# A change to a kernel

A Trainium2 kernel in Tile. Each change is traced through the code before it is run; then its result is given, and at the end why.

## The inputs

From the reference program:

~~~python
D_MODEL = 1024
BATCH = 1
SEQ = 1024
DEPTH = 1
MEM_LEN = 256
CHUNK = 128
SG_GROUPS = 8
SG_GROUP_DIM = 64
SG_WIDTH = SG_GROUPS * SG_GROUP_DIM
MLA_HEADS = 8
MLA_NOPE = 64
MLA_ROPE = 32
MLA_V = 64
MLA_QK = MLA_NOPE + MLA_ROPE
MLA_Q_RANK = 384
MLA_KV_RANK = 256
MLA_WIDTH = MLA_HEADS * MLA_V
MEM_HEADS = 4
MEM_HEAD_DIM = 128
MEM_WIDTH = MEM_HEADS * MEM_HEAD_DIM
N_BRANCH = 3
D_FF = 2816
ROPE_BASE = 10000.0
EPS = 1e-6
Q_BLOCK = 128
NEG = -1e30
COL_U = 0
COL_V = COL_U + SG_WIDTH
COL_CQ = COL_V + SG_WIDTH
COL_CKV = COL_CQ + MLA_Q_RANK
COL_KR = COL_CKV + MLA_KV_RANK
COL_QM = COL_KR + MLA_ROPE
COL_GATE = COL_QM + MEM_WIDTH
IN_COLS = COL_GATE + N_BRANCH * D_MODEL
kernel_name = "hybrid_gated_sgu_mla_memxattn_macaron"
_drawn_inputs = setup_inputs
def setup_inputs(seed: int = 0) -> dict:
    key = jax.random.key(seed)
    ks = iter(jax.random.split(key, 40))
    def nrm(shape, scale):
        return jax.random.normal(next(ks), shape, jnp.float32) * scale
    def gain(n):
        return 1.0 + nrm((DEPTH, n), 0.05)
    L = DEPTH
    d = D_MODEL
    x = nrm((BATCH, SEQ, d), 1.0)
    mem = nrm((BATCH, MEM_LEN, d), 1.0)
    offset = jax.random.randint(next(ks), (BATCH, 1), 0, 1024, dtype=jnp.int32)
    positions = offset + jnp.arange(SEQ, dtype=jnp.int32)[None, :]
    return {
        "x": x,
        "mem": mem,
        "positions": positions,
        "ffn1_norm": gain(d),
        "ffn1_w_gu": nrm((L, d, 2 * D_FF), d ** -0.5),
        "ffn1_w_down": nrm((L, D_FF, d), D_FF ** -0.5),
        "mix_norm": gain(d),
        "w_in": nrm((L, d, IN_COLS), d ** -0.5),
        "b_gate": nrm((L, N_BRANCH * d), 0.02),
        "sg_ln_g": gain(SG_WIDTH),
        "sg_ln_b": nrm((L, SG_WIDTH), 0.02),
        "sg_w": nrm((L, SG_GROUPS, CHUNK, CHUNK), 0.5 * CHUNK ** -0.5),
        "sg_b": 1.0 + nrm((L, SG_GROUPS, CHUNK), 0.1),
        "mla_cq_norm": gain(MLA_Q_RANK),
        "mla_w_uq": nrm((L, MLA_Q_RANK, MLA_HEADS * MLA_QK), MLA_Q_RANK ** -0.5),
        "mla_ckv_norm": gain(MLA_KV_RANK),
        "mla_w_ukv": nrm((L, MLA_KV_RANK, MLA_HEADS * (MLA_NOPE + MLA_V)), MLA_KV_RANK ** -0.5),
        "mla_q_norm": gain(MLA_QK),
        "mla_k_norm": gain(MLA_QK),
        "mem_norm": gain(d),
        "mem_w_kv": nrm((L, d, 2 * MEM_WIDTH), d ** -0.5),
        "mem_q_norm": gain(MEM_HEAD_DIM),
        "mem_k_norm": gain(MEM_HEAD_DIM),
        "w_branch_a": nrm((L, SG_WIDTH, d), SG_WIDTH ** -0.5),
        "w_branch_b": nrm((L, MLA_WIDTH, d), MLA_WIDTH ** -0.5),
        "w_branch_c": nrm((L, MEM_WIDTH, d), MEM_WIDTH ** -0.5),
        "w_out": nrm((L, d, d), d ** -0.5),
        "ffn2_norm": gain(d),
        "ffn2_w_gu": nrm((L, d, 2 * D_FF), d ** -0.5),
        "ffn2_w_down": nrm((L, D_FF, d), D_FF ** -0.5),
    }
def setup_inputs(seed=0):
    import zlib
    import numpy as np
    out = dict(_drawn_inputs(seed))
    spreads = {}
    factors = {'ffn1_norm': 2.752,
     'b_gate': 8.0,
     'sg_ln_g': 53.845,
     'sg_ln_b': 200.0,
     'mla_cq_norm': 8.0,
     'mla_ckv_norm': 8.0,
     'mla_q_norm': 8.0,
     'mla_k_norm': 8.0,
     'mem_norm': 8.0,
     'mem_q_norm': 8.0,
     'mem_k_norm': 8.0,
     'ffn2_norm': 3.354,
     'sg_b': 8.0}
    for name, (base, spread) in spreads.items():
        noise = np.random.default_rng([zlib.crc32(name.encode()), seed]).standard_normal(out[name].shape)
        drawn = base * np.exp(spread * noise) if base else spread * noise
        out[name] = __import__('jax').numpy.asarray(drawn.astype(out[name].dtype))
    for name, factor in factors.items():
        out[name] = (out[name] * factor).astype(out[name].dtype)
    return out
~~~

## The kernel

This version passes the check below. Parts that the changes do not touch are left out, as marked.

~~~python
from contextlib import ExitStack, nullcontext
import concourse.bass as bass
import concourse.tile as tile
from concourse import mybir
from concourse._compat import with_exitstack
from concourse.masks import make_identity
F32 = mybir.dt.float32
F32R = mybir.dt.float32r
BF16 = mybir.dt.bfloat16
I32 = mybir.dt.int32
ACT = mybir.ActivationFunctionType
ALU = mybir.AluOpType
AXX = mybir.AxisListType.X
P = 128
D = 1024
S = 1024
DT = D // P
NT = S // P
F = 2816
FT = F // P
SGW = 512
# ... lines 22 to 25 left out
QK = NOPE + ROPE
VD = 64
QR = 384
KVR = 256
MH = 4
MD = 128
ML = 256
EPS = 1e-6
# ... lines 34 to 40 stand in the diff
        self.tc, self.nc, self.a, self.out, self.last = tc, tc.nc, a, out, None
        pool = lambda name, bufs=1, **k: ctx.enter_context(tc.tile_pool(name=name, bufs=bufs, **k))
        self.const = pool("const")
        self.small = pool("small", 4)
        self.hp = pool("hp", 16)
        self.xp = pool("xp", 10)
        self.wp = pool("wp")
        self.tp = pool("tp")
        self.ps = pool("ps", 1, space=bass.MemoryType.PSUM)
        self.dram = pool("dram", 1, space=bass.MemoryType.DRAM)
    def h4(self, dt=F32):
        return self.hp.tile([P, 2, 512], dt, name="h4", tag="h", bufs=16)
    def hrows(self):
        t = [[self.h4(F32R) for _ in range(2)] for _ in range(DT // 2)]
        return [tuple(x[:, d % 2] for x in t[d // 2]) for d in range(DT)]
    def x4(self, dt=F32):
        return self.xp.tile([P, 2, 512], dt, name="x4", tag="x", bufs=10)
    def split_pair(self, room=None):
        return tuple((room or self.x4)(F32R).rearrange("p a w -> p (a w)") for _ in range(2))
    def raw(self):
        return self.wp.tile([P, D], F32, name="raw", tag="raw", bufs=3)
    def wide(self, tag):
        return self.wp.tile([P, D], F32R, name=tag, tag=tag, bufs=5)
    def row(self):
        return self.tp.tile([P, 512], F32, name="t", tag="t", bufs=6)
    def fetch(self, src, rooms=()):
        n, width = src.shape[1:]
        per, rooms = D // width, list(rooms)
        for k0 in range(0, n, per):
            m = min(per, n - k0)
            raw = rooms.pop(0)().rearrange("p a w -> p (a w)") if rooms else self.raw()
            raw = raw[:, :m * width]
            self.nc.sync.dma_start(raw, src[:, k0:k0 + m, :].rearrange("p k w -> p (k w)"))
            yield m, width, raw
    def load(self, src, tiles=None, **kw):
        return self.convert(self.fetch(src), tiles, **kw)
    def convert(self, fetched, tiles=None, pool=()):
        out, at = [], 0
        for m, width, raw in fetched:
            hi, lo = tiles() if tiles else (self.wide("whi"), self.wide("wlo"))
# ... lines 81 to 86 left out
    def mm(self):
        return self.pm.tile([P, 2, 512], F32, name="mm", tag="mm", bufs=2)
# ... lines 89 to 92 left out
    def bank(self):
        return self.ps.tile([P, 512], F32, name="bank", tag="b", bufs=4)
    def split(self, hi, lo, src, eng=None):
        self.nc.scalar.copy(hi, src)
        return (eng or self.nc.vector).tensor_tensor(lo, src, hi.bitcast(F32), op=ALU.subtract)
# ... lines 98 to 100 left out
    def split_gain(self, hi, lo, src, g):
        self.nc.scalar.activation(hi, src, ACT.Copy, scale=g)
        self.nc.vector.scalar_tensor_tensor(
            lo, in0=src, scalar=g, in1=hi.bitcast(F32), op0=ALU.mult, op1=ALU.subtract
# ... lines 105 to 109 left out
        self.last = mmul(out, s[1], m[0], start=False, stop=last, **kw)
# ... lines 111 to 144 left out
    def stat(self, nm, n):
        return self.small.tile([P, n], F32, name=nm, tag=nm)
# ... lines 147 to 150 left out
    def constants(self):
        nc, const = self.nc, self.const
        self.ident = const.tile([P, P], F32, name="ident")
# ... lines 154 to 156 left out
        warm = const.tile([P, 1], F32, name="warm")
# ... lines 158 to 160 left out
        for _ in range(9):
# ... lines 162 to 174 left out
    def late_constants(self):
        nc, a, const = self.nc, self.a, self.const
        def load(name, shape):
            t = const.tile(shape, F32, name="c_" + name)
            nc.sync.dma_start(t, a[name])
            return t
        self.b_gate = load("b_gate", [P, 3 * DT])
        self.g_mix, self.g_ffn2, self.g_mem = (load(n + "_norm", [P, DT]) for n in ("mix", "ffn2", "mem"))
        self.g_cq = load("mla_cq_norm", [P, QR // P])
        self.sg_b = load("sg_b", [P, SGG])
# ... lines 185 to 207 left out
    def rope_tables(self, rope_g, pos_i, inv):
# ... lines 209 to 241 left out
        for key, unit in (("h", 2**22), ("m", 2**11), ("i", 1)):
            c = Fraction(unit) / (2 * pi)
            c -= round(c)
            hi = Fraction(round(c * 2**12), 2**12)
# ... lines 246 to 301 left out
    def token_sums(self, acc, late=False, bank=None):
# ... lines 303 to 311 left out
    def norm_scale(self, r, late=False, bank=None):
        n = r.shape[-1]
        b = (bank or self.bank)()
        for t in range(n):
            i = self.nc.tensor.transpose(
                b[:, t * P:(t + 1) * P], r[:, t:t + 1].to_broadcast([P, P]), self.ident)
            if late and t == 0:
                self.after(i, self.last)
        self.final = i
        return b[:, :n * P]
# ... lines 322 to 326 left out
    def norm_put(self, hi, lo, x, g, scale):
        self.nc.vector.scalar_tensor_tensor(x, in0=x, scalar=g, in1=scale, op0=ALU.mult, op1=ALU.mult)
        self.split(hi, lo, x)
# ... lines 330 to 333 left out
    def to_feature(self, dst, srcs, gain=None):
        nc = self.nc
        b = self.bank()
        m = srcs[0].shape[-1]
        for k, s in enumerate(srcs):
            nc.tensor.transpose(b[:m, k * P:(k + 1) * P], s, self.ident)
        v = b[:m, :len(srcs) * P]
        if gain is None:
            self.split(dst[0], dst[1], v)
        else:
            self.split_gain(dst[0], dst[1], v, gain)
    def latent(self, h):
# ... lines 346 to 352 left out
        def c_q(hf):
            acc, cols = None, slice(hf * 512, hf * 512 + 512)
# ... lines 355 to 363 left out
        with tc.tile_pool(name="lat", bufs=1) as p:
            wkv = self.load(
# ... lines 366 to 396 left out
    def qkv(self, cq, ckv, krr, krs, eps):
# ... lines 398 to 401 left out
        T = 2
# ... lines 403 to 456 left out
    def branches(self, br, yt, sink):
        nc, a, w = self.nc, self.a, {}
        steps = [(dt, hf) for hf in range(2) for dt in range(3)]
        steps += [(dt, hf) for dt in range(3, DT) for hf in range(2)]
        def weights(d):
            if d not in w:
                x = self.load(a["w_branch"][br, d // 2])
                w[d // 2 * 2], w[d // 2 * 2 + 1] = x[:4], x[4:]
        weights(0)
        yield
        for n, (dt, hf) in enumerate(steps):
            for d, _ in steps[n:n + 2]:
                weights(d)
            sig = self.row()
            nc.sync.dma_start(sig, self.sig[br * DT + dt][:, hf])
            b = self.bank()
            self.branch(b, w[dt], yt, hf)
            sink(dt, hf, sig, b)
            yield
    def branch_pairs(self, br, yt, more, room, steps, sink):
        nc, a, w, t = self.nc, self.a, {}, {}
        for dt, hf in steps:
            if dt not in w:
                x = self.load(a["w_branch"][br, dt // 2])
                w[dt], w[dt + 1] = x[:4], x[4:]
            if dt not in t:
                t[dt] = [x() for x in ((self.x4, room) if room else (self.x4,) if dt % 2 == 0 else ())]
                for x, src in zip(t[dt], (self.sig[br * DT + dt], more[dt])):
                    nc.sync.dma_start(x, src)
            x = [x[:, hf] for x in t[dt]]
            for src in (self.sig[br * DT + dt], more[dt])[len(x):]:
                x.append(self.row())
                nc.sync.dma_start(x[-1], src[:, hf])
            sig, m = x
            b = self.bank()
            self.branch(b, w[dt], yt, hf)
            nc.vector.tensor_tensor(sig, sig, b, op=ALU.mult)
            nc.gpsimd.tensor_tensor(sig, sig, m, op=ALU.add)
            sink(dt, hf, t[dt][0] if room else sig)
    def branch(self, ps, wb, yt, hf):
        for j in range(4):
            self.mm3(ps, wb[j], tuple(x[:, hf * 512:hf * 512 + 512] for x in yt[j]), j == 0, j == 3)
    def gelu_rows(self, dst, h, w, pairs):
        gelu = lambda d, x: self.nc.scalar.activation(d, x, ACT.Gelu)
        ps = [self.mm() for _ in range(2)] if pairs else [self.bank() for _ in range(4)]
        for d in range(DT):
            for i in range(4):
# ... lines 504 to 510 stand in the diff
        if True:
            ln_g = self.bcast_row(p, "ln_g", a["sg_ln_g"], SGW)
            ln_b = self.bcast_row(p, "ln_b", a["sg_ln_b"], SGW)
            ws = self.raw().rearrange("p (g t) -> p g t", g=SGG)
            nc.sync.dma_start(ws, a["sg_w"])
            nc.gpsimd.affine_select(
                out=ws, in_=ws, compare_op=ALU.is_ge, fill=0.0, base=0,
                pattern=[[0, SGG], [1, P]], channel_multiplier=-1,
            )
# ... lines 520 to 535 stand in the diff
                    r = self.rms(mv[:, :, 1], 2, 1)
                    for k in range(2):
                        nc.vector.scalar_tensor_tensor(
                            v[:, k], in0=v[:, k], scalar=mv[:, k, 0:1], in1=ln_g, op0=ALU.subtract, op1=ALU.mult)
# ... lines 540 to 572 stand in the diff
    def head_norm(self, x, ps):
        nc = self.nc
        nh = 2 * MH
        ss = self.stat("hn_ss", nh)
        for k in range(2):
            sq = self.row()
            nc.scalar.activation(sq, ps[k], ACT.Square)
            nc.scalar.copy(x[:, k].rearrange("p h d -> p (h d)"), ps[k])
            nc.vector.tensor_reduce(
                ss[:, k * MH:(k + 1) * MH], sq.rearrange("p (h d) -> p h d", d=MD), axis=AXX, op=ALU.add)
# ... lines 583 to 585 left out
    def squares(self, srcs):
        nc = self.nc
        ts = [self.wide(n).bitcast(F32) for n in ("whi", "wlo")]
        for t, src in zip(ts, srcs):
            for rows, x in src:
                nc.sync.dma_start(t[rows].rearrange("p (a w) -> p a w", a=x.shape[1]), x)
        yield
        for t in ts:
# ... lines 594 to 599 stand in the diff
        v, row = self.nc.vector, self.row()
        v.tensor_tensor(row, t[:, :512], t[:, 512:], op=ALU.add)
        v.tensor_tensor(row[:, :ML], row[:, :ML], row[:, ML:], op=ALU.add)
        self.m_r = self.const.tile([P, ML // P], F32, name="m_r")
        v.tensor_copy(self.m_r, self.rms(self.token_sums(row[:, :ML]), ML // P, D))
    def query_squares(self, z, pair):
        half = lambda o: slice(o * P // 2, (o + 1) * P // 2)
        return self.squares([[(half(o), z[ZQ + 2 * pair + o][half(n)]) for o in range(2)] for n in range(2)])
    def query_roots(self, pair, t):
        nc = self.nc
        b = self.bank()[:, :NT * 2]
        for n in range(NT):
            nc.tensor.matmul(b[:, 2 * n:2 * n + 2], t[:, n * P:(n + 1) * P], self.pick, start=True, stop=True)
        if pair == 0:
            self.mq_r, self.mq_nr = (
                self.const.tile([P, NT * MH], F32, name=n).rearrange("p (t h) -> p t h", h=MH) for n in ("mq_r", "mq_nr"))
        c = slice(2 * pair, 2 * pair + 2)
        nc.vector.tensor_copy(self.mq_r[:, :, c], self.rms(b, NT * 2, MD).rearrange("p (t h) -> p t h", h=2))
        nc.gpsimd.tensor_scalar(self.mq_nr[:, :, c], self.mq_r[:, :, c], -1.0, None, op0=ALU.mult)
# ... lines 619 to 634 stand in the diff
        def product(w):
            ps = self.mm()
            for d in range(DT):
                for i in range(2):
# ... lines 639 to 647 stand in the diff
        for hh in range(0, MH, 2):
            self.to_feature(
                tuple(t[:, hh:hh + 2].rearrange("p h m -> p (h m)") for t in kt),
                [x[:, t, hh + k] for k in range(2) for t in range(2)], self.mk_g,
            )
        self.split(vv[0], vv[1], ps)
        return kt, vv
    def mem_queries(self, pair, rooms):
        out = []
        for o in range(2):
            qs = next(rooms)
            for t, src in zip(qs, self.mq[2 * pair + o]):
                self.nc.sync.dma_start(t.bitcast(F32), src)
            out.append(qs)
        return out
    def mem_attention(self, qt, rooms, kt, vv, filler):
# ... lines 664 to 666 left out
        def scores(i, k):
            t = 2 * i + k
            sc = self.mm().rearrange("p a (b m) -> p (a b) m", b=2)
            for hh in range(MH):
                self.mm3(
                    sc[:, hh], tuple(x[:, t * P:(t + 1) * P] for x in qt[hh]), tuple(x[:, hh] for x in kt),
                    True, True)
            mx = self.stat("m_mx", MH)
            nc.vector.tensor_reduce(mx, sc, axis=AXX, op=ALU.min)
            nc.vector.tensor_tensor(mx, mx, r[:, t], op=ALU.mult)
            pr = rooms[t % len(rooms)]
            sm = self.stat("m_sm", MH)
            for hh in range(MH):
                nc.scalar.activation(
                    pr[:, hh], sc[:, hh], ACT.Exp, bias=mx[:, hh:hh + 1], scale=nr[:, t, hh:hh + 1],
                    accum_out=sm[:, hh:hh + 1])
            rs = self.stat("m_rs", MH)
            nc.vector.reciprocal(rs, sm)
            nc.gpsimd.tensor_tensor(pr, pr, rs.unsqueeze(2).to_broadcast([P, MH, ML]), op=ALU.mult)
            st[i, k] = pr
        def turn(i, k):
            if k == 0:
                st[i] = [tuple(self.wide(n).rearrange("p (h q) -> p h q", h=MH) for n in ("whi", "wlo")) for _ in range(2)]
            pr = st.pop((i, k))
            for m in range(2):
                self.to_feature4(
                    tuple(t[:, :, k * P:(k + 1) * P] for t in st[i][m]),
                    [pr[:, hh, m * P:(m + 1) * P] for hh in range(MH)])
        def value(i):
            pt = st.pop(i)
            for pair in range(MH // 2):
                o = self.bank().rearrange("p (b q) -> p b q", b=2)
                for hh in (2 * pair, 2 * pair + 1):
                    for m in range(2):
                        s = tuple(t[:, m, hh * MD:(hh + 1) * MD] for t in vv)
                        self.mm3(o[:, hh % 2], s, tuple(t[:, hh] for t in pt[m]), m == 0, m == 1)
                for hh in (2 * pair, 2 * pair + 1):
                    self.split(*(t[:, 2 * i * P:2 * (i + 1) * P] for t in yt[hh]), o[:, hh % 2])
        S, T, V = scores, turn, value
# ... lines 706 to 714 stand in the diff
        return yt
    def to_feature4(self, dst, srcs):
        b = self.bank().rearrange("p (c t) -> p c t", c=4)
        for k, s in enumerate(srcs):
            self.nc.tensor.transpose(b[:, k], s, self.ident)
        self.split(dst[0], dst[1], b)
    def attention(self):
        nc, tc = self.nc, self.tc
        scale = QK ** -0.5
        vv = [self.h4(F32R).rearrange("p a (x s d) -> p (a x) s d", s=2, d=VD) for _ in range(NT)]
        for i in range(0, NT, 2):
            raw = self.raw().rearrange("p (t d) -> p t d", t=2)
            nc.sync.dma_start(raw, self.vd[:, i:i + 2])
            for t in range(2):
                v = vv[i + t]
                for o in range(2):
                    src = raw[:, t].rearrange("p (x o d) -> p x o d", o=2, d=VD)[:, :, o]
                    d = v.rearrange("p (x o) s d -> p x o s d", o=2)[:, :, o]
                    self.split(d[:, :, o], d[:, :, 1 - o], src)
        yt, st, qkt, pair, ysum, inv = [], {}, {}, {}, {}, {}
        with tc.tile_pool(name="att", bufs=1) as p:
            self.causal_mask(p)
            gq = self.stat("a_gq", 1)
            nc.gpsimd.tensor_scalar(gq[:QK], self.g_ev["q"], -scale, None, op0=ALU.mult)
            gain = {"q": gq[:QK], "k": self.g_ev["k"]}
            def prepare(h):
                if h % 2 == 0:
# ... lines 742 to 744 left out
                    yt.append(self.split_pair())
                qkt[h] = [tuple(x[:QK] for x in self.split_pair(self.h4)) for _ in range(2)]
                for i in range(0, NT, 4):
                    for n, dst in (("k", qkt[h][1]), ("q", qkt[h][0])):
                        yield
                        self.to_feature(
                            tuple(x[:, i * P:(i + 4) * P] for x in dst),
# ... lines 752 to 781 left out
            def turn(h, j):
                prs, out = st[h, j], []
                for c in range(j + 1):
                    if c % 2 == 0:
                        hi, lo = (self.wide(n).rearrange("p (c q) -> p c q", c=2) for n in ("whi", "wlo"))
                    b = self.bank()
                    order = (2 * c + 1, 2 * c)
                    for s, kk in enumerate(order):
                        for t in range(2):
                            if kk <= 2 * j + t:
                                at = (2 * s + t) * P
                                nc.tensor.transpose(b[:, at:at + P], prs[t][:, kk * P:(kk + 1) * P], self.ident)
                    dst = hi[:, c % 2], lo[:, c % 2]
# ... lines 795 to 801 left out
            def value(h, j):
# ... lines 803 to 816 left out
                if h % 2 and j % 2:
# ... lines 818 to 830 left out
                    cols = slice((j - 1) * 2 * P, (j + 1) * 2 * P)
# ... lines 832 to 849 left out
    def mixer(self, norm):
# ... lines 851 to 856 left out
        pairs = lambda n: [tuple(x[:, i] for x in norm.op[n][p]) for p in range(2) for i in range(2)]
# ... lines 858 to 870 left out
        first = [(d, f) for f in range(2) for d in range(4)]
# ... lines 872 to 877 left out
    def project(self, merged, norm, sink):
        nc, a = self.nc, self.a
        tasks = []
        for half in range(2):
            for c in range(DT):
                w = self.load(a["w_out"][c])
                b = self.bank()
                for k in range(DT):
                    self.mm3(b, w[k], merged[half][k], k == 0, k == DT - 1)
# ... lines 887 to 889 left out
                sink(half, c)
                if tasks:
                    tasks.pop(0)()
            tasks = norm.first() if half == 0 else tasks
        for t in tasks:
            t()
    def store(self, rows, half, c):
        cols = slice(half * 512, half * 512 + 512)
        n = 1 if half == 1 and c >= DT - 2 else 2
        if n == 1 or c % 2:
            self.nc.sync.dma_start(
                self.out[c - n + 1:c + 1, :, cols].rearrange("c p t -> p c t"),
                rows.t[half, c // 2][:, c % 2 - n + 1:c % 2 + 1])
    def run(self):
        nc, tc, a = self.nc, self.tc, self.a
        x1d, x2d = (self.dram.tile([2, DT // 2, P, 2, 512], F32, name=n) for n in ("x1d", "x2d"))
        def from_input(rows, half, p):
            cols = slice(half * 512, half * 512 + 512)
            nc.sync.dma_start(
                rows.take(half, p), a["x"][2 * p:2 * p + 2, :, cols].rearrange("c p t -> p c t"))
        def keep(dst, rows, half, c):
            if c % 2:
                nc.sync.dma_start(dst[half, c // 2], rows.t[half, c // 2])
        with tc.tile_pool(name="f1", bufs=1) as fp, self.banks("f1ps") as self.pm:
            self.constants()
            g_ffn1 = self.const.tile([P, DT], F32, name="g_ffn1")
            norm = OpNorm(self, Rows(self), lambda: g_ffn1, True)
            ffn = SwiGLU(self, a["ffn1_w_gu"], a["ffn1_w_down"], fp, norm, 1)
# ... lines 918 to 924 stand in the diff
            norm = OpNorm(self, rows, lambda: self.g_mix)
            gates = Gates(self, a["w_gate"], fp, norm)
            r0 = self.const.tile([P, 4], F32, name="r0")
            def sink(half, c):
                add = norm.square(half, c)
                keep(x1d, rows, half, c)
# ... lines 931 to 934 left out
            def turn():
                norm.turn(0)
                scale = self.row()
                nc.scalar.copy(scale, norm.s[0])
                norm.s[0] = scale
            do = lambda f, *x: lambda: f(*x)
            E = mybir.EngineType
            with tc.manual_schedule(engines={E.PE, E.SP, E.DVE, E.Activation}):
                ffn.down(
                    rows, lambda half, p: from_input(rows, half, p), sink,
                    {(5, 2): [do(norm.tokens, 0), root], (5, 3): [turn]},
                    {(1, 0): [do(gates.first, 0)], (1, 4): [do(gates.sums, 0)],
                     (5, 3): [do(norm.high, 0), do(norm.low, 0)], (5, 4): [do(norm.apart, 0), do(gates.first, 1)],
                     (5, 5): [do(norm.high, 1)], (6, 0): [do(norm.low, 1)], (6, 1): [do(norm.apart, 1)],
                     (6, 4): [do(gates.turned, 0), do(gates.sums, 1)]},
                    late)
                gates.units(
                    (0, 1), {0: gates.w0[0], 1: {}}, ([(1, "t")], [(0, "a")]),
                    [lambda: None, do(gates.fetch, 2, [self.x4, gates.w4])], third=(2, [self.x4, gates.w4], ()))
# ... lines 954 to 957 left out
        with tc.tile_pool(name="f2", bufs=1) as fp, self.banks("f2ps") as self.pm:
            rows = Rows(self)
            for half in range(2):
                for p in range(DT // 2):
                    nc.sync.dma_start(rows.take(half, p), x1d[half, p])
            norm = OpNorm(self, rows, lambda: self.g_ffn2)
            ffn = SwiGLU(self, a["ffn2_w_gu"], a["ffn2_w_down"], fp, norm, 2)
# ... lines 965 to 979 left out
class Rows:
    def __init__(self, k):
        self.k, self.t = k, {}
    def take(self, half, p):
        self.t[half, p] = t = self.k.x4()
        return t
    def __call__(self, half, c):
        return self.t[half, c // 2][:, c % 2]
class OpNorm:
    def __init__(self, k, rows, gain, scaled=False):
        self.k, self.x, self.t, self.gain, self.scaled = k, rows, rows, gain, scaled
        self.acc, self.r, self.s, self.op, self.rows = {}, {}, {}, {}, {}
# ... lines 992 to 1008 left out
    def sums(self, half):
# ... lines 1010 to 1024 left out
    def put(self, name, p, src, room=None):
        self.put_later(name, p, src, room)()
    def put_later(self, name, p, src, room=None):
        k = self.k
        hi, lo = ((room or k.h4)(F32R) for _ in range(2))
        self.op.setdefault(name, {})[p] = (hi, lo)
        return k.split_later(hi, lo, src)
    def first(self):
        return [lambda: self.sums(0), lambda: self.turn(0), lambda: self.part(0), lambda: self.part(1)]
    def high(self, p):
        self.rows[p] = [self.norm(0, 2 + p)]
    def low(self, p):
        b12 = self.norm(0, p)
        self.k.nc.vector.tensor_tensor(b12, self.rows[p][0], b12, op=ALU.subtract)
# ... lines 1039 to 1058 left out
class Seven:
    def __init__(self, k, w, pool, norm):
        self.k, self.nc, self.norm, self.w, self.pool = k, k.nc, norm, w, pool
        self.quad, self.made, self.mark, self.extra = {}, {}, None, []
# ... lines 1063 to 1066 left out
    def fetch(self, f, rooms=None):
# ... lines 1068 to 1071 left out
    def sums(self, f, rooms=None, order="3241"):
        for _ in self.sum_steps(f, rooms, order):
            pass
    def sum_steps(self, f, rooms=None, order="3241"):
# ... lines 1076 to 1087 left out
    def weights(self, f, part):
        d, low = self.weights_later(f, part)
        low()
        return d
    def weights_later(self, f, part):
        k, q = self.k, self.quad[f]
        src, names = {
            "a": (q[0], ("a11", "a12")), "s": (q[2:3], ("s2", "s1")), "t": (q[3:], ("s3", "s4")),
            "l": (q[1][:, :1], ("a22",))}[part]
        src, n = src[0] if part in "st" else src, len(names)
        hi, lo = (k.wide(x).rearrange("p (a w) -> p a w", a=2)[:, :n] for x in ("whi", "wlo"))
        return {x: (hi[:, i], lo[:, i]) for i, x in enumerate(names)}, k.split_later(hi, lo, src)
    def product(self, out, w, name, op, first=True, js=range(4)):
        for j in js:
            m = tuple(x[:, j % 2] for x in self.norm.op[op][j // 2])
            s = tuple(x[:, j * P:(j + 1) * P] for x in w[name])
            self.k.mm3(out, s, m, first and j == 0, j == 3, skip_group_check=True)
# ... lines 1105 to 1107 left out
        for _ in self.unit_steps(f):
            pass
    def unit_steps(self, f, after=False):
# ... lines 1111 to 1151 left out
    def units(self, fs, w=(), fill=((), ()), asides=(), turn=6, third=None, count=3):
# ... lines 1153 to 1182 left out
        def put(name, src, room=None):
# ... lines 1184 to 1213 left out
        f3, rooms, amid = third
# ... lines 1215 to 1237 left out
        for _ in range(3):
# ... lines 1239 to 1241 left out
        for _ in steps:
# ... lines 1243 to 1245 left out
        then.append(self.emit(g, 0, 0, p1[g], x[g], p1[g]))
        steps = self.unit_steps(f3, True)
        next(steps)
# ... lines 1249 to 1252 left out
        next(steps)
        self.emit(g, 1, 1, v1[g], y[g])
        next(steps)
# ... lines 1256 to 1259 left out
        for _ in steps:
            pass
class Gates(Seven):
    def __init__(self, k, w, pool, norm):
        super().__init__(k, w, pool, norm)
        self.z = [k.dram.tile([P, 2, 512], F32, name=f"gate{i}") for i in range(ZB)]
        self.q = k.dram.tile([MH, 2, P, S], F32, name="mq")
        self.o, self.w0, self.later = {}, {}, []
    def first(self, f):
        x4, w4, raw = self.k.x4, self.w4, self.raw
        self.fetch(f, ([raw, raw, raw, x4], [w4, w4, x4, x4])[f])
    def turned(self, f):
        self.w0[f] = self.weights(f, "t")
    def emit(self, f, i, half, row, ps, into=None):
        k, n = self.k, 2 * f + i
        if n not in self.o:
            self.o[n] = [(self.w4 if n == 3 else self.raw)(), 0]
        o = self.o[n]
        d = o[0][:, half]
        if row is not None:
            self.add(d, row, ps)
# ... lines 1281 to 1293 stand in the diff
        qs = k.wide("whi"), k.wide("wlo")
        k.split_gain(*qs, t.rearrange("p a w -> p (a w)"), k.gq_m)
        for x, q in zip(qs, self.q[head]):
# ... lines 1297 to 1311 stand in the diff
                        self.nc.sync.dma_start(norm.t.t[0, p], x1d[0, p])
                    norm.s[0] = k.norm_scale(r0)
                    for p in range(2):
                        norm.norm(0, p)
                self.extra += self.later[:1] + [lambda x=x: got.append(next(x)) for x in jobs.get(n, ())]
                del self.later[:1]
                steps = self.unit_steps(f)
                next(steps)
                if n in sums:
                    sums[n](got.pop())
                for _ in steps:
# ... lines 1323 to 1325 left out
class SwiGLU(Seven):
    KT = FT // 2
    def __init__(self, k, w_gu, w_down, pool, norm, n):
        super().__init__(k, w_gu, pool, norm)
        self.w_down, self.hid = w_down, {}
        self.td = {
            i: k.dram.tile([P, self.KT, 512], F32, name=f"td{i}_{n}")
# ... lines 1333 to 1340 left out
    def emit(self, f, i, half, row, ps, into=None):
        silu = lambda out, x: self.nc.scalar.activation(out, x, ACT.Silu)
        h = self.hidden(f)[:, 1 - half]
        if row is None:
            silu(h, ps)
        elif i == 0:
            c = self.k.row() if into is None else into
            self.add(c, row, ps)
            silu(c, c)
            return lambda: self.gate(f, 1, c)
        elif half == 0:
            self.add(h, row, ps)
# ... lines 1353 to 1355 left out
    def start(self, load_x, load_g):
        k, nc, norm, E = self.k, self.nc, self.norm, mybir.EngineType
        v = nc.vector
        bank = {0: [k.bank() for _ in range(2)], 1: [k.single() for _ in range(2)]}
        scale, gate, gains = [], [], []
# ... lines 1361 to 1382 left out
        def first(n):
            for t, i in zip(self.quad[0], (n, 1 - n)):
                at = 2 * (t is self.quad[0][1]) + i
# ... lines 1386 to 1405 left out
        with k.tc.manual_schedule(engines={E.PE, E.DVE, E.Activation, E.SP}):
# ... lines 1407 to 1429 left out
            w = {1: self.weights(1, "t")}
# ... lines 1431 to 1445 left out
            rows(1, range(DT))
            leave(1)
            self.sums(2)
            self.hid[3] = self.w4()
            def amid():
                finish()
                self.fetch(4, [k.x4] * 2)
            self.units(
                (1, 2), {**w, 2: {}}, ((), [(2, "t")]),
                [lambda: None, lambda: (keep(1), self.fetch(3, [k.x4] * 2))], 4, (3, None, [amid]), 0)
            self.spill(0, self.w4, v)
            self.spill(1, None, v)
    def spill(self, j, room=None, eng=None):
# ... lines 1459 to 1461 left out
        b11, b12, b21, b22 = h1[:, 0], h1[:, 1], h2[:, 0], h2[:, 1]
        sub = lambda d, x, y: (eng or nc.gpsimd).tensor_tensor(d, x, y, op=ALU.subtract)
        t1, t2, t3, t4 = ta[:, 0], ta[:, 1], tb[:, 0], tb[:, 1]
        sub(t1, b12, b11)
        sub(t2, b22, t1)
        sub(t3, b22, b12)
# ... lines 1468 to 1478 stand in the diff
    def down(self, rows, load, sink, pre={}, post={}, aside=iter(())):
        k, nc, KT = self.k, self.nc, self.KT
        A11, A21, A22, A12 = range(4)
        quad, r, x = [[] for _ in range(KT)], [], rows
        steps = [range(j, min(j + 2, KT)) for j in range(0, KT, 2)]
        last = len(steps) - 1
# ... lines 1485 to 1495 left out
        todo, ready, split, acts, late = list(order), {}, {}, {}, []
# ... lines 1497 to 1499 left out
        def fetch(n, s):
            js = steps[s]
            for i in loops[n][2]:
                for j in js:
                    if len(quad[j]) == i:
                        t = (k.h4 if i < 2 or j < 5 else self.w4)()
# ... lines 1506 to 1515 left out
        def prepare(n, s):
            i, js = loops[n][0], steps[s]
            m, t = len(js), ready.pop((n, s))
            wh, wl = (k.wide(y).rearrange("p (a w) -> p a w", a=2) for y in ("whi", "wlo"))
# ... lines 1520 to 1528 left out
        def loop(n):
            then = loops[n][3]
            banks, held = [(k.single if n % 2 else k.bank)() for _ in range(4)], []
            for s, js in enumerate(steps):
# ... lines 1533 to 1542 left out
                if (n, s) != order[-2]:
                    for c in range(4):
                        cols = slice(c * P, c * P + P)
# ... lines 1546 to 1566 left out
        def first(b):
            def f(c):
                if not r:
                    t = [self.w4() for _ in range(2)]
                    r.extend(t[i // 2][:, i % 2] for i in range(4))
                nc.scalar.activation(r[c], b[c], ACT.Copy, scale=0.5)
            return f
        def u2(b):
            def f(c):
                nc.vector.scalar_tensor_tensor(r[c], in0=b[c], scalar=0.5, in1=r[c], op0=ALU.mult, op1=ALU.add)
            return f
        def more(half, c0):
            def f(c):
                tt(x(half, c0 + c), x(half, c0 + c), r[c], op=ALU.add)
# ... lines 1581 to 1585 left out
            def f(c):
                add = sink(half, c0 + c)
                flush()
                if add:
                    late.append(add)
            return f
        plus = lambda b, half, c0: lambda c: acc(c0 + c, half, b[c])
        for _ in range(3):
# ... lines 1594 to 1596 left out
        plan(1, (2, 2), first(b))
# ... lines 1598 to 1615 left out
def layout(inputs):
    import numpy as np
    c = np.ascontiguousarray
    i = {k: np.asarray(v) for k, v in inputs.items()}
    r = {"x": c(i["x"].reshape(S, D).T).reshape(DT, P, S)}
    r["mem"] = c(i["mem"].reshape(ML, DT, P).transpose(2, 1, 0))
    r["positions"] = c(i["positions"].reshape(NT, P).T)
    r["inv_freq"] = (10000.0 ** (-np.arange(ROPE // 2) / (ROPE // 2))).astype(np.float32)
    def cols(w, width):
        k, n = w.shape
        return c(w.reshape(k // P, P, n // width, width).transpose(2, 1, 0, 3))
    for f in ("ffn1", "ffn2"):
        w = i[f + "_w_gu"].reshape(2, 4, P, 2, FT, P).transpose(4, 2, 3, 0, 1, 5)
        w = np.stack([w[:, :, 0, 0], w[:, :, 0, 1], w[:, :, 1, 1], w[:, :, 1, 0]], 2)
        r[f + "_w_gu"] = c(w.reshape(FT, P, 4, 512))
        r[f + "_w_down"] = i[f + "_w_down"].reshape(FT, P, D)
    for n in ("ffn1_norm", "mix_norm", "ffn2_norm", "mem_norm", "mla_cq_norm"):
# ... lines 1633 to 1644 stand in the diff
    for n in ("sg_ln_g", "sg_ln_b", "mla_ckv_norm", "mla_q_norm", "mla_k_norm"):
        r[n] = i[n].reshape(-1)
    r["sg_w"] = c(i["sg_w"].reshape(SGG, P, P).transpose(2, 0, 1))
    r["sg_b"] = c(i["sg_b"].reshape(SGG, P).T)
    w = cols(i["mla_w_uq"].reshape(QR, H * QK), H * QK // 2)
    r["mla_w_uq"] = c(w.transpose(1, 0, 2, 3).reshape(P, 2 * QR // P, H * QK // 2))
    r["mla_w_ukv"] = cols(i["mla_w_ukv"].reshape(KVR, H * (NOPE + VD)), H * (NOPE + VD) // 2)
    r["mem_w_kv"] = cols(i["mem_w_kv"].reshape(D, 2 * MH * MD), MH * MD)
    for n in ("mem_q_norm", "mem_k_norm"):
        r[n] = i[n].reshape(MD, 1)
    w = np.stack([cols(i["w_branch_" + n].reshape(-1, D), P) for n in "abc"])
    r["w_branch"] = c(w.reshape(3, DT // 2, 2, P, 4, P).transpose(0, 1, 3, 2, 4, 5)).reshape(3, DT // 2, P, 8, P)
    r["w_out"] = cols(i["w_out"].reshape(D, D), P)
    return r
def kernel(**inputs):
    import numpy as np
# ... lines 1661 to 1666 left out
    for name, arr in layout(inputs).items():
        arrays[f"in_{name}_dram"] = arr
        aps[name] = nc.dram_tensor(
            f"in_{name}_dram", arr.shape, _mybir.dt.from_np(arr.dtype), kind="ExternalInput"
        ).ap()
    out = nc.dram_tensor("out_0_dram", (DT, P, S), F32, kind="ExternalOutput").ap()
# ... lines 1673 to 1675 left out
    return np.ascontiguousarray(r.results[0]["out_0_dram"].reshape(D, S).T).reshape(1, S, D)
~~~

## The check

Each version is built for the chip and then run in the instruction-level simulator with its race detector on. The run must end, and the outputs must be finite and agree with the reference within bounds. A version can fail by a data race, a semaphore race, a deadlock, NaN or inf, wrong values, a read of memory that it has not written, or a refusal by the build. The simulator fills memory that was never written with NaN and refuses most reads of bytes that still belong to an earlier tile. Tile gives a tile its slot at its first write; tiles of one tag take their slots in the order in which the code first writes them, while other ready work may be reordered; a deadlock over slots is found when the kernel is built.

## Change 1, to the kernel above

~~~diff
--- before.py
+++ after.py
@@ -34,7 +34,8 @@
 NEG = -1e30
 MAGIC = 1.5 * 2.0**23
 ZQ = 3 * DT
-ZB = ZQ + MH
+ZU = ZQ + MH
+ZB = ZU + SGW // P
 RSQRT = 1573622528.0
 class Kernel:
     def __init__(self, ctx, tc, a, out):
@@ -504,7 +505,7 @@
                 b = ps[i // 2][:, i % 2] if pairs else ps[i]
                 self.mm3(b, tuple(x[:, i * P:(i + 1) * P] for x in h[d]), w[d], d == 0, d == DT - 1)
         for i, b in enumerate(ps):
-            gelu(dst[:, 2 * i:2 * i + 2] if pairs else dst[:, i], b)
+            gelu(dst[i] if pairs else dst[i // 2][:, i % 2], b)
     def sgu(self, h, p, sink):
         nc, a, tc = self.nc, self.a, self.tc
         v8 = lambda tag, dt=F32R: p.tile([P, 4, SGW], dt, name=tag, tag=tag, bufs=2)
@@ -520,16 +521,16 @@
             whi, wlo = (x.rearrange("p (g t) -> p g t", g=SGG) for x in self.split_pair())
             self.split(whi, wlo, ws)
             w = self.load(a["w_v"])
-            vs = []
-            for hf in range(2):
+            vs, yt = [], []
+            def take(hf):
                 vhi, vlo = (v8(n) for n in ("v_hi", "v_lo"))
                 vs.append((vhi, vlo))
-                rows = p.tile([P, 4, SGW], F32, name="u")
+                rows = [(self.h4 if hf else self.x4)() for _ in range(2)]
                 self.gelu_rows(rows, h[hf], w, hf == 0)
                 for i in range(0, 4, 2):
                     st = self.small.tile([P, 2, 6], F32, name="bn", tag="bn")
                     mv = self.small.tile([P, 2, 2], F32, name="mv", tag="mv")
-                    v = rows[:, i:i + 2]
+                    v = rows[i // 2]
                     for k in range(2):
                         nc.vector.bn_stats(st[:, k], v[:, k])
                         nc.vector.bn_aggr(mv[:, k], st[:, k])
@@ -540,33 +541,35 @@
                         nc.vector.scalar_tensor_tensor(
                             v[:, k], in0=v[:, k], scalar=r[:, k:k + 1], in1=ln_b, op0=ALU.mult, op1=ALU.add)
                     self.split(vhi[:, i:i + 2], vlo[:, i:i + 2], v)
-            w = self.load(a["w_u"])
-            yt = [self.split_pair() for _ in range(4)]
-            for hf in range(2):
-                u, v = p.tile([P, 4, SGW], F32, name="u"), vs[hf]
-                if hf:
-                    mt = self.mem_rows()
-                    branch = self.branches(0, yt, sink)
-                    next(branch)
-                self.gelu_rows(u, h[hf], w, hf == 0)
-                if hf:
-                    nc.scalar.activation(self.stat("warm", 1), u[:, 3, SGW - 1:], ACT.Exp)
-                    rooms = [v8(n).rearrange("p (a b) w -> p a (b w)", a=2) for n in ("v_hi", "v_lo")]
-                    late = self.mem_queries(1, iter([tuple(x[:, i] for x in rooms) for i in range(2)]))
-                    queries = self.mem_queries(0, iter(lambda: self.split_pair(self.h4), None)) + late
+            def mix(hf):
+                if not yt:
+                    yt.extend(self.split_pair() for _ in range(4))
+                m, v = p.tile([P, 4, SGW], F32, name="u"), vs[hf]
                 for g in range(SGG):
                     b = self.bank()[:, :4 * SGW // SGG].rearrange("p (c d) -> p c d", c=4)
                     cols = slice(g * SGW // SGG, (g + 1) * SGW // SGG)
                     self.mm3(b, (whi[:, g], wlo[:, g]), tuple(x[:, :, cols] for x in v), True, True)
-                    nc.vector.scalar_tensor_tensor(
-                        u[:, :, cols], in0=b, scalar=self.sg_b[:, g:g + 1], in1=u[:, :, cols],
-                        op0=ALU.add, op1=ALU.mult)
+                    nc.scalar.activation(m[:, :, cols], b, ACT.Identity, bias=self.sg_b[:, g:g + 1])
                 for j in range(4):
-                    self.to_feature(
-                        tuple(t[:, hf * 512:hf * 512 + 512] for t in yt[j]),
-                        [u[:, c, j * P:(j + 1) * P] for c in range(4)],
-                    )
-            kv = self.mem_kv(mt, lambda n: [next(branch) for _ in range(n)])
+                    u = self.row()
+                    nc.sync.dma_start(u, self.z[ZU + j][:, hf])
+                    b = self.bank()
+                    for c in range(4):
+                        nc.tensor.transpose(b[:, c * P:(c + 1) * P], m[:, c, j * P:(j + 1) * P], self.ident)
+                    nc.vector.tensor_tensor(u, u, b, op=ALU.mult)
+                    self.split(*(t[:, hf * 512:hf * 512 + 512] for t in yt[j]), u)
+            take(0)
+            mt = self.mem_rows()
+            take(1)
+            nc.scalar.activation(self.stat("warm", 1), vs[1][0][:, 3, SGW - 1:].bitcast(F32), ACT.Exp, scale=0.0)
+            mix(0)
+            rooms = [v8(n).rearrange("p (a b) w -> p a (b w)", a=2) for n in ("v_hi", "v_lo")]
+            late = self.mem_queries(1, iter([tuple(x[:, i] for x in rooms) for i in range(2)]))
+            kv = self.mem_kv(mt)
+            queries = self.mem_queries(0, iter(lambda: self.split_pair(self.h4), None)) + late
+            mix(1)
+            branch = self.branches(0, yt, sink)
+            next(branch)
             rooms = [v8(n, F32) for n in ("v_hi", "v_lo")]
             rooms = [x.rearrange("p (a h) (b m) -> p a (h b) m", a=2, b=2)[:, k] for x in rooms for k in range(2)]
             return self.mem_attention(queries, rooms, *kv, branch)
@@ -594,6 +597,34 @@
             nc.scalar.activation(t, t, ACT.Square)
         nc.gpsimd.tensor_tensor(ts[0], ts[0], ts[1], op=ALU.add)
         yield ts[0]
+    def rounded(self, src, dst, scaled=None):
+        nc = self.nc
+        hi, lo = self.wide("whi"), self.wide("wlo")
+        x = lo.bitcast(F32)
+        nc.sync.dma_start(x.rearrange("p (a w) -> p a w", a=src.shape[1]), src)
+        yield
+        if scaled:
+            scaled(x)
+        self.split(hi, lo, x)
+        for d, t in zip(dst, (hi, lo)):
+            nc.sync.dma_start(d, t.bitcast(F32))
+        yield
+    def weight_jobs(self):
+        self.wkv = self.dram.tile([2, 4, 2, P, D], F32, name="wkv")
+        return [self.rounded(self.a["mem_w_kv"][g][:, 2 * c:2 * c + 2], self.wkv[g, c])
+                for g in range(2) for c in range(4)]
+    def row_jobs(self):
+        self.mrows = self.dram.tile([2, 2, P, D], F32, name="mrows")
+        def scaled(n):
+            def f(x):
+                scale = self.norm_scale(self.m_r)
+                for c in range(4):
+                    at = slice(c * ML, c * ML + ML)
+                    self.nc.vector.scalar_tensor_tensor(
+                        x[:, at], in0=x[:, at], scalar=self.g_mem[:, 4 * n + c:4 * n + c + 1], in1=scale,
+                        op0=ALU.mult, op1=ALU.mult)
+            return f
+        return [self.rounded(self.a["mem"][:, 4 * n:4 * n + 4], self.mrows[n], scaled(n)) for n in range(2)]
     def mem_squares(self):
         return self.squares([[(slice(0, P), self.a["mem"][:, 4 * n:4 * n + 4])] for n in range(2)])
     def mem_root(self, t):
@@ -619,16 +650,12 @@
     def mem_rows(self):
         views = lambda ts: [t[:, i].rearrange("p (c m) -> p c m", m=ML)[:, c]
                             for t in ts for i in range(2) for c in range(2)]
-        x4 = [self.h4() for _ in range(2)]
-        x, hi, lo = views(x4), *(views([self.h4(F32R) for _ in range(2)]) for _ in range(2))
-        for n, t in enumerate(x4):
-            self.nc.sync.dma_start(
-                t.rearrange("p a (b m) -> p (a b) m", b=2), self.a["mem"][:, 4 * n:4 * n + 4])
-        scale = self.norm_scale(self.m_r, late=True, bank=lambda: self.mm()[:, 0])
-        for c in range(DT):
-            self.norm_put(hi[c], lo[c], x[c], self.g_mem[:, c:c + 1], scale)
-        return hi, lo
-    def mem_kv(self, mt, fill):
+        ts = [[self.h4(F32R) for _ in range(2)] for _ in range(2)]
+        for t, src in zip(ts, self.mrows):
+            for x, y in zip(t, src):
+                self.nc.sync.dma_start(x.bitcast(F32).rearrange("p a w -> p (a w)"), y)
+        return [views([t[i] for t in ts]) for i in range(2)]
+    def mem_kv(self, mt):
         nc, a = self.nc, self.a
         kt, vv = (tuple(self.h4(F32R) for _ in range(2)) for _ in range(2))
         kt = tuple(t.rearrange("p a (b m) -> p (a b) m", b=2) for t in kt)
@@ -639,9 +666,16 @@
                     s = tuple(x[d][:, i * P:(i + 1) * P] for x in mt)
                     self.mm3(ps[:, i], s, w[d], d == 0, d == DT - 1)
             return ps
-        fill(3)
-        ps = product(self.load(a["mem_w_kv"][0]))
-        w = self.load(a["mem_w_kv"][1])
+        def weights(g):
+            out = []
+            for c in range(4):
+                ts = self.wide("whi"), self.wide("wlo")
+                for t, src in zip(ts, self.wkv[g, c]):
+                    nc.sync.dma_start(t.bitcast(F32), src)
+                out += [tuple(t[:, i * 512:i * 512 + 512] for t in ts) for i in range(2)]
+            return out
+        ps = product(weights(0))
+        w = weights(1)
         x = self.h4().rearrange("p a (h d) -> p a h d", h=MH)
         self.head_norm(x, [ps[:, 0], ps[:, 1]])
         ps = product(w)
@@ -706,9 +740,9 @@
         F = lambda: next(filler, None)
         yt = [self.split_pair(self.h4) for _ in range(MH)]
         for f, *x in (
-                (S, 0, 0), (F,), (S, 0, 1), (F,), (F,), (T, 0, 0), (S, 1, 0), (F,), (T, 0, 1), (S, 1, 1), (F,),
-                (V, 0), (F,), (T, 1, 0), (S, 2, 0), (F,), (T, 1, 1), (S, 2, 1), (F,), (V, 1), (F,), (T, 2, 0),
-                (S, 3, 0), (F,), (T, 2, 1), (S, 3, 1), (F,), (V, 2), (T, 3, 0), (F,), (T, 3, 1), (F,), (V, 3)):
+                (F,), (F,), (S, 0, 0), (F,), (S, 0, 1), (F,), (F,), (T, 0, 0), (S, 1, 0), (F,), (T, 0, 1), (S, 1, 1),
+                (F,), (V, 0), (F,), (T, 1, 0), (S, 2, 0), (F,), (T, 1, 1), (S, 2, 1), (F,), (V, 1), (F,), (T, 2, 0),
+                (S, 3, 0), (F,), (T, 2, 1), (S, 3, 1), (F,), (V, 2), (F,), (T, 3, 0), (F,), (T, 3, 1), (F,), (V, 3)):
             f(*x)
         for _ in filler:
             pass
@@ -918,7 +952,7 @@
             ffn.start(
                 lambda half, p: from_input(norm.t, half, p),
                 lambda: nc.sync.dma_start(g_ffn1, a["ffn1_norm"]))
-            ffn.up(4)
+            ffn.up(4, self.weight_jobs())
             late = self.late_constants()
             next(late)
             rows = Rows(self)
@@ -1281,13 +1315,15 @@
             ps = d
         if n < ZQ:
             self.nc.scalar.activation(d, ps, ACT.Sigmoid, bias=k.b_gate[:, n:n + 1])
+        elif n >= ZU:
+            self.nc.scalar.activation(d, ps, ACT.Gelu)
         elif row is None:
             self.nc.scalar.copy(d, ps)
         o[1] += 1
         if o[1] == 2:
             t = self.o.pop(n)[0]
             self.nc.sync.dma_start(self.z[n], t)
-            if n >= ZQ:
+            if ZQ <= n < ZU:
                 self.later.append(lambda: self.parts(n - ZQ, t))
     def parts(self, head, t):
         k = self.k
@@ -1297,15 +1333,17 @@
             self.nc.sync.dma_start(q, x.bitcast(F32))
     def run(self, x1d, r0):
         k, norm, x4, w4 = self.k, self.norm, self.k.x4, self.w4
-        last, queries = ZQ // 2 - 1, (ZQ // 2, ZQ // 2 + 1)
+        units = [3, 4, ZQ // 2, 5, 6, ZQ // 2 + 1, *range(7, ZQ // 2), ZU // 2, ZU // 2 + 1]
         rows, pairs, got = k.mem_squares(), [k.query_squares(self.z, p) for p in range(2)], []
-        jobs = {0: [rows], 1: [rows], 4: [pairs[0]], 5: [pairs[0]], 7: [pairs[1]], 8: [pairs[1]]}
-        sums = {2: k.mem_root, 6: lambda t: k.query_roots(0, t), 9: lambda t: k.query_roots(1, t)}
+        mem = k.row_jobs()
+        jobs = {0: [rows], 1: [rows], 4: [mem[0]], 5: [mem[0], pairs[0]], 6: [pairs[0]], 7: [mem[1]],
+                8: [mem[1], pairs[1]], 9: [pairs[1]]}
+        sums = {2: k.mem_root, 7: lambda t: k.query_roots(0, t), 10: lambda t: k.query_roots(1, t)}
         E = mybir.EngineType
         with k.tc.manual_schedule(engines={E.PE}):
-            for n, f in enumerate([3, 4, queries[0], 5, 6, queries[1], *range(7, last + 1)]):
+            for n, f in enumerate(units):
                 self.fetch(f, [x4] * 4 if n % 2 == 0 else [x4, w4, x4, w4])
-                if f == last:
+                if f == units[-1]:
                     k.w_cq = list(k.fetch(k.a["w_cq"], [x4, x4]))
                     for p in range(2):
                         norm.t.t[0, p] = w4()
@@ -1468,11 +1506,13 @@
         sub(t4, b21, t2)
         for n, t in (("b11", b11), ("b21", b21), ("b22", b22), ("t3", t3), ("t1", t1), ("t2", t2), ("t4", t4)):
             nc.sync.dma_start(self.td[n][:, j], t)
-    def up(self, first):
+    def up(self, first, jobs=()):
         with self.k.tc.manual_schedule(engines={mybir.EngineType.PE}):
             for f in range(first, FT):
                 if f not in self.quad:
                     self.fetch(f)
+                for x in jobs[(f - first) // 2:][:1]:
+                    self.extra.append(lambda x=x: next(x))
                 self.unit(f)
                 if f % 2 and f < FT - 1:
                     self.spill(f // 2)
@@ -1633,12 +1673,12 @@
         r[n] = c(i[n].reshape(-1, P).T)
     w = i["w_in"].reshape(D, -1)
     at = 0
-    r["w_u"], at = cols(w[:, at:at + SGW], SGW)[0], at + SGW
+    w_u, at = w[:, at:at + SGW], at + SGW
     r["w_v"], at = cols(w[:, at:at + SGW], SGW)[0], at + SGW
     r["w_cq"], at = c(cols(w[:, at:at + QR], P).transpose(1, 0, 2, 3)).reshape(P, -1, P), at + QR
     r["w_ckv"], at = cols(w[:, at:at + KVR + ROPE], KVR + ROPE)[0], at + KVR + ROPE
     w_qm, at = w[:, at:at + MH * MD], at + MH * MD
-    w = np.concatenate([w[:, at:], w_qm], 1).reshape(2, 4, P, ZB // 2, 2, P).transpose(3, 2, 4, 0, 1, 5)
+    w = np.concatenate([w[:, at:], w_qm, w_u], 1).reshape(2, 4, P, ZB // 2, 2, P).transpose(3, 2, 4, 0, 1, 5)
     w = np.stack([w[:, :, 0, 0], w[:, :, 0, 1], w[:, :, 1, 1], w[:, :, 1, 0]], 2)
     r["w_gate"] = c(w.reshape(ZB // 2, P, 4, 512))
     r["b_gate"] = c(i["b_gate"].reshape(3 * DT, P).T)
~~~

### Trace

1. Hunks in order.
   - Constants: `ZU = ZQ + MH` = 28 and `ZB = 32`.
   - `gelu_rows`: `dst` becomes a list of two `[P, 2, 512]` tiles.
   - `sgu`: split into `take` and `mix`. Touches tags x, h, `u`, `v_hi`/`v_lo`, t and PSUM tag b; ACT Identity adds the bias.
   - `rounded`, `weight_jobs`, `row_jobs`: new DRAM tiles `wkv` and `mrows`, tags whi/wlo, one bank for the scale.
   - `mem_rows`, `mem_kv`: load the prepared halves; `fill` goes.
   - `mem_attention`: filler order.
   - `ffn.up(4, self.weight_jobs())`.
   - `Gates.emit`: Gelu for n >= 28.
   - `Gates.run`: unit list, jobs, sums.
   - `up`: takes jobs.
   - `layout`: u columns move into `w_gate`.

2. Layout. After the qm slice, `w[:, at:]` holds 3072 gate columns; adding 512 and 512 gives 4096 = 16·2·128. `reshape(2, 4, P, ZB // 2, 2, P)` fits and gives 16 units. Block n = 2f+i, so u blocks 28..31 are units 14 and 15. `w_u` starts at column 0, matching `COL_U`. The shape closes.

3. Unit list: `[3, 4, 12, 5, 6, 13, 7, 8, 9, 10, 11, 14, 15]`, 13 entries, n = 0..12. The old list had 11, ending at n = 10. Both last indices are even, so the last fetch takes `[x4] * 4` in both. `units[-1]` = 15 triggers the `w_cq` fetch. Room parity is unchanged.

4. `emit` for n = 28: `add(d, row, ps)`, `ps = d`, then Gelu on `d`, or Gelu straight from `ps` when `row` is None. The old `elif row is None` copy is skipped for those blocks, and `d` is still written. After two halves, `z[n]` is stored; `ZQ <= n < ZU` keeps `parts` to heads 0..3. Indices up to 31 lie within the `range(ZB)` list.

5. Is `z[ZU + j][:, hf]` the right orientation? Each `z` tile is feature by (half, 512 tokens), as `branches` reads `sig`. In `mix`, transposing `m[:, c, j*P:(j+1)*P]` puts features on partitions and tokens of chunk c in columns. The product is therefore gelu(u)·(mix + b) in feature layout, as before. `sg_b[:, g:g+1]` is a per-partition bias on token position, the old scalar. The multiply has one PSUM input. Legal and equal.

6. `weight_jobs` makes 8 generators in order (g, c). `up` runs f = 4..21: f=4,5 take job 0; f=12,13 job 4; f=18,19 job 7; f=20,21 slice past the end. Each generator yields twice, so two `next` calls never raise StopIteration. `lambda x=x` binds correctly. The second `next` loads nothing: it splits and stores.

7. Inside `rounded`, `x` is a bitcast of `lo`. `split` first copies x to `hi` on ACT, then DVE writes `lo = x - hi` in place, element on element. The ACT read must precede the DVE write; the DVE input `hi` carries that order and Tile tracks it. `hi` is first written in the second step, so it takes no slot during the wait; `lo` holds one of five `wlo` slots over a unit. Its release needs DMA, ACT and DVE work, with no later PE step for weights. No cycle appears there.

8. `zip(dst, (hi, lo))` asks `dst` for a third element, whereas `zip(qs, self.q[head])` stops at its tuple first. Whether iterating that DRAM view ends cleanly is builder behaviour not printed; a small risk.

9. `mrows`: `src` is `[P, 4, 256]`, so flat position c·256 is feature block 4n+c. `scaled` uses gain 4n+c and scale `[P, 256]` from two transposes of `m_r`. `mem_rows` loads flat, and `views` enumerates t, i, c as n·4 + i·2 + c. Both agree. `m_r` is written by `mem_root` at n=2, before first use at n=5.

10. `wkv[g, c]` holds d = 2c, 2c+1 of 512 columns; `weights` rebuilds eight pairs in order d. All writes come before the reads in code, through one DRAM tile.

11. Does `got.pop()` get the right value? n=0,1 push None, ts0; n=2 pops ts0. n=4 pushes None; n=5 None, None; n=6 ts0. At n=7 the mem[1] job is queued before `next(steps)`, and pushes a None when it runs. If `unit_steps` runs extras before its first yield, pop yields None and `query_roots` fails at build. Earlier no sum index had a job. The lines of `unit_steps` are left out, so the place is open. n=10 has no job and pops the ts0 of n=9.

12. Query reads: pair 0 is `z[24]`, `z[25]`, written in unit 12 at n=2, read at n=5. Pair 1 is `z[26]`, `z[27]` from n=5, read at n=8. Safe in order.

13. PE work now sits in an extra: `norm_scale` takes a `bank()` at n=5 and n=8, while the unit holds some of tag b's four. How many is on left-out lines; `query_roots` also takes a bank inside a unit, but at another point. A slot deadlock is possible but not shown.

14. SBUF slots in `sgu`. x: whi/wlo of `ws` 2, plus 8 of `yt` = 10; the two rows of `take(0)` are dead before `yt` is written. h: `mem_rows` 4 and `take(1)` 2, beside the remaining normalized rows; if those are eight per half, 14 of 16. Later kt 2, vv 2, queries 4, yt 8 = 16, after mt, x and rows die. That is an exact fit.

15. `v_hi`/`v_lo` have two slots: `vs[0]`, `vs[1]`. The third is written by `late`, after `mix(0)` reads `vs[0]`; the score rooms come after `mix(1)` reads `vs[1]`. Tag `u` now holds `m` in both halves, fully written over 8 groups × 64 columns × 4 chunks. No unwritten bytes.

16. The warm-up Exp uses scale 0.0 on written `vs[1]` data: exp(0) = 1, finite. Removing `fill(3)` removes no data wait, since the filler still drains with `for _ in filler`; `branch` is made after `mix(1)` completes `yt`.

17. Weighing. No printed line gives a certain fault: layout, indices and lifetimes agree. The open places are the iteration of the DRAM view (step 8), the position of extras in `unit_steps` (step 11) and bank counts there (step 13). The riskiest new access is the exact h fit around `mem_rows`, closed by the last reads of `h[0]` in `take(0)`. A pass is expected, with a build-time failure the main alternative.

Verdict before the run: it passes the check (chance of passing: 73 in 100).

### Result

The version passed the check. It also gave the right result on a Trainium2 chip.

## Why change 1 passed

A near version produced NaN or inf:

~~~text
NonfiniteError: dt.float32@v_hi_8831_set+2047:[[2048, 128], [1, 1]]_acted has 12 nonfinite elements, 9.375%
~~~

From that version to this one:

~~~diff
--- before.py
+++ after.py
@@ -562,5 +562,5 @@
             mt = self.mem_rows()
             take(1)
-            nc.scalar.activation(self.stat("warm", 1), vs[1][0][:, 3, SGW - 1:].bitcast(F32), ACT.Exp)
+            nc.scalar.activation(self.stat("warm", 1), vs[1][0][:, 3, SGW - 1:].bitcast(F32), ACT.Exp, scale=0.0)
             mix(0)
             rooms = [v8(n).rearrange("p (a b) w -> p a (b w)", a=2) for n in ("v_hi", "v_lo")]
~~~

The easiest place to break is the warm-up Exp after `take(1)`. Its result goes to a `warm` stat that no printed line reads, but the check also rejects a nonfinite value on the way. Before the change it read `u[:, 3, SGW - 1:]`, a Gelu output that had not yet been multiplied, of ordinary size. Now it reads `vs[1][0][:, 3, SGW - 1:]`, which is `v_hi` after `in1=ln_g` and `in1=ln_b` were applied. The inputs scale `sg_ln_g` by 53.845 and `sg_ln_b` by 200.0, so the gain is near 54 and the bias has a spread of 200 × 0.02 = 4. A normalized value of about 1.65 already gives roughly 89, where fp32 exp overflows.

The line that holds is `ACT.Exp, scale=0.0`. The Trainium skill gives the activation as func(scale × in + bias); no bias is passed, so for finite input every partition computes exp(0) = 1.

The near version lacks only that `scale=0.0`. Its message names `v_hi`, offset 2047 = 3 × 512 + 511, the same element, with 128 partitions and one column. Twelve of 128 is the 9.375% reported. The finite-value rule comes from the check and the message, the overflow from the code and input factors.

The trace in hindsight. Step 16 covered the deciding line: "exp(0) = 1, finite". It did not say that the same read without the scale overflows, nor work out the size of `vs[1]` from the factor 53.845.

Step 17 is false in "the exact h fit around `mem_rows`": step 14's own count there is 14 of 16, on its assumption of eight rows per half; the fit of 16 comes later (2 + 2 + 4 + 8).

The pass settles the doubts of steps 8, 11 and 13, which rested on builder behaviour or left-out lines: the iteration ends, the popped value serves, and no slot deadlock was found.

To carry over. When a warm-up activation is moved to a different source tile, work out that tile's range from the input factors and check that the function stays finite on it, or that a scale of 0.0 makes the argument independent of finite data.
